# A change to a kernel

A Trainium2 kernel in raw Bass for eight cores. Each change is traced through the code before it is run; then its result is given, and at the end why.

## The inputs

From the reference program:

~~~python
D_MODEL = 1024
BATCH = 8
SEQ = 4096
DEPTH = 1
DEC_BATCH = 128
DEC_SEQ = 1
PAST_LEN = 16384
N_META = 16
MIX_WIDTH = D_MODEL
ATTN_WIDTH = MIX_WIDTH // 2
POOL_WIDTH = MIX_WIDTH - ATTN_WIDTH
HEAD_DIM = 64
N_HEADS = ATTN_WIDTH // HEAD_DIM
N_KV_HEADS = max(1, N_HEADS // 4)
GQA_GROUP = N_HEADS // N_KV_HEADS
WINDOW = 128
BLOCK = 128
SM_SCALE = HEAD_DIM ** -0.5
POOL_WINDOWS = (2, 4, 8, 16)
N_POOL_GROUPS = len(POOL_WINDOWS)
POOL_GROUP_WIDTH = POOL_WIDTH // N_POOL_GROUPS
POOL_STATE = max(POOL_WINDOWS) - 1
D_FF = ((8 * D_MODEL // 3 + 127) // 128) * 128
CONV_WIDTH = 3
CONV_STATE = CONV_WIDTH - 1
QKV_WIDTH = (N_HEADS + 2 * N_KV_HEADS) * HEAD_DIM
IN_WIDTH = QKV_WIDTH + POOL_WIDTH
RMS_EPS = 1e-6
F32 = jnp.float32
def setup_inputs(seed: int = 0) -> dict:
    key = jax.random.key(seed)
    ks = jax.random.split(key, 24)
    def nrm(k, shape, scale):
        return jax.random.normal(k, shape, F32) * scale
    def gain(k, shape):
        return 1.0 + nrm(k, shape, 0.05)
    return {
        'x_prompt': nrm(ks[0], (BATCH, SEQ, D_MODEL), 1.0),
        'x_sample': nrm(ks[1], (DEC_BATCH, DEC_SEQ, D_MODEL), 1.0),
        'cache_k': nrm(ks[2], (DEPTH, DEC_BATCH, WINDOW, N_KV_HEADS, HEAD_DIM), 1.0),
        'cache_v': nrm(ks[3], (DEPTH, DEC_BATCH, WINDOW, N_KV_HEADS, HEAD_DIM), 1.0),
        'state_pool': nrm(ks[4], (DEPTH, DEC_BATCH, POOL_STATE, POOL_WIDTH), 1.0),
        'state_conv': nrm(ks[5], (DEPTH, DEC_BATCH, CONV_STATE, 2 * D_FF), 1.0),
        'meta': nrm(ks[6], (N_META, D_MODEL), 1.0),
        'w_in': nrm(ks[7], (DEPTH, D_MODEL, IN_WIDTH), D_MODEL ** -0.5),
        'b_in': nrm(ks[8], (DEPTH, IN_WIDTH), 0.02),
        'sinks': nrm(ks[9], (DEPTH, N_HEADS), 1.0),
        'w_pool': nrm(ks[10], (DEPTH, N_POOL_GROUPS, POOL_GROUP_WIDTH, POOL_GROUP_WIDTH), POOL_GROUP_WIDTH ** -0.5),
        'pool_scale': 1.0 + nrm(ks[11], (DEPTH, POOL_WIDTH), 0.1),
        'g_attn_out': gain(ks[12], (DEPTH, ATTN_WIDTH)),
        'g_pool_out': gain(ks[13], (DEPTH, POOL_WIDTH)),
        'w_o': nrm(ks[14], (DEPTH, MIX_WIDTH, D_MODEL), MIX_WIDTH ** -0.5),
        'g_pre_mix': gain(ks[15], (DEPTH, D_MODEL)),
        'g_post_mix': gain(ks[16], (DEPTH, D_MODEL)),
        'g_pre_ffn': gain(ks[17], (DEPTH, D_MODEL)),
        'g_post_ffn': gain(ks[18], (DEPTH, D_MODEL)),
        'w_up': nrm(ks[19], (DEPTH, D_MODEL, 2 * D_FF), D_MODEL ** -0.5),
        'conv_w': nrm(ks[20], (DEPTH, CONV_WIDTH, 2 * D_FF), CONV_WIDTH ** -0.5),
        'conv_b': nrm(ks[21], (DEPTH, 2 * D_FF), 0.02),
        'w_down': nrm(ks[22], (DEPTH, D_FF, D_MODEL), D_FF ** -0.5),
    }
~~~

## The kernel

This version passes the check below. Parts that the changes do not touch are left out, as marked.

~~~python
import contextlib
import numpy as np
import concourse.bass as bass
import concourse.mybir as mybir
from concourse.bass_utils import run_bass_kernel_spmd
F32 = mybir.dt.float32
BF16 = mybir.dt.bfloat16
AF = mybir.ActivationFunctionType
ALU = mybir.AluOpType
AX = mybir.AxisListType
D = 1024
NIN = 1280
DFF = 2816
# ... lines 14 to 17 left out
NS = 16
# ... lines 19 to 25 left out
class Banks:
    def __init__(self):
        self.freed_by = {}
    def claim(self, bank, sem, value):
        before = self.freed_by.get(bank)
        self.freed_by[bank] = (sem, value)
        return before
def build_program():
# ... lines 34 to 42 left out
    d.ck = din("ck", [NS, 128, 128])
    d.cv = din("cv", [NS, 128, 128])
    d.spool = din("spool", [NS, 15, 512])
    d.sconv = din("sconv", [NS * 2, NUP])
# ... lines 47 to 73 left out
    d.k_sample = dout("k_sample", [NS, 128, 128])
    d.v_sample = dout("v_sample", [NS, 128, 128])
    d.pool_sample = dout("pool_sample", [NS, 15, 512])
    d.conv_sample = dout("conv_sample", [NS, 2, NUP])
    d.x1 = nc.dram_tensor("x1_scratch", [128, D], F32, kind="Internal").ap()
    with contextlib.ExitStack() as top:
        t = Names()
        s = Names()
        def sb(stack, name, shape, dtype):
            return stack.enter_context(nc.sbuf_tensor(name, list(shape), dtype))
        def ring(stack, name, shape, dtype, n):
            return [sb(stack, "%s%d" % (name, i), shape, dtype) for i in range(n)]
        def sem(name):
            return top.enter_context(nc.semaphore(name))
        t.ps = top.enter_context(nc.psum_tensor("ps", [128, 8, 512], F32))
# ... lines 89 to 92 left out
        t.stat = ring(top, "stat", [128, 8], F32, 8)
# ... lines 94 to 101 left out
        t.z = ring(top, "z", [128, D], F32, 2)
# ... lines 103 to 122 left out
        s.a_xb = sem("a_xb")
        s.a_xT = sem("a_xT")
        s.a_tr = sem("a_tr")
# ... lines 126 to 131 stand in the diff
        s.probs = sem("probs")
        s.qk = sem("qk")
        s.pt0_sb = sem("pt0_sb")
# ... lines 135 to 171 left out
        s.ident_ready = sem("ident_ready")
        s.win = sem("win")
        s.u0 = sem("u0")
# ... lines 175 to 180 stand in the diff
        s.p_zero = sem("p_zero")
        s.sd = sem("sd")
        s.es = sem("es")
# ... lines 184 to 189 left out
        s.g_sq = sem("g_sq")
        s.s_max = sem("s_max")
        s.s_exp = sem("s_exp")
# ... lines 193 to 199 stand in the diff
        s.rd = sem("rd")
        s.d_attns = sem("d_attns")
        s.win_sum = sem("win_sum")
# ... lines 203 to 253 left out
            t.b_v = sb(s1, "b_v", [128, 128], F32)
            t.b_k = sb(s1, "b_k", [128, 128], F32)
            t.g_post_mix_bc = sb(s1, "g_post_mix_bc", [128, D], F32)
            t.B = sb(s1, "B", [128, 8, 256], BF16)
# ... lines 258 to 269 left out
            t.kv_out = sb(s1, "kv_out", [128, 256], F32)
# ... lines 271 to 323 left out
        with contextlib.ExitStack() as s2:
# ... lines 325 to 329 left out
            t.ssq2 = ring(s2, "ssq_f", [128, 4], F32, 8)
# ... lines 331 to 362 left out
def bank(t, i):
    return t.ps[:, i, :]
def bank_bf(t, i):
    return t.ps[:, i, :].bitcast(BF16).rearrange("p (c t) -> p c t", c=8)
def mean_sq(e, t, s, st, out, in_, n, done):
    e.tensor_scalar(out=out, in0=in_, scalar1=1.0 / n, scalar2=EPS, op0=ALU.mult, op1=ALU.add).then_inc(done, 1)
ORD = list(range(1, 13)) + [0] + list(range(13, 33))
POS = {B: p for p, B in enumerate(ORD)}
NSLOT = len(ORD)
FIRST_CHUNKS = ("k", "q0", "q1", "q2", "q3", "u3", "u2", "u1", "u0")
CHUNKS = ("k", "q0", "q1", "u3", "u2", "u1", "u0", "q2", "q3")
PARTS = ((("k",), ("q0",), ("q1",)), (("u3",), ("u2",), ("u1",)), (("u0",), ("v1",), ("q2",)), (("q3",), ("v2", "v3"), ("v4",)))
GROUP_ORDER = (3, 2, 1, 0)
TRB, PTB, PVB = 0, 5, 6
PTBS = (PTB, TRB)
# ... lines 378 to 388 stand in the diff
    B = ORD[p]
    if B == 0 or super_of(B) == 8:
        return None, None
    return super_of(B) + 1, (B - 1) % 4
def norm_of_slot(p):
    B = ORD[p]
    return B + 8 if 0 < B <= 28 else None
def norm_after_slot(p):
    for n in range(p + 1, NSLOT):
        if norm_of_slot(n) is not None:
            return norm_of_slot(n) if norm_of_slot(p) is not None or p < 0 else None
# ... lines 400 to 402 left out
def ring_bank(st, key, sem, value):
    return take_bank(st, key, RING[len(st.ring) % 3], sem, value)
def take_bank(st, key, bk, sem, value):
    st.ring[key] = bk
    return bk, st.banks.claim(bk, sem, value)
def parts_of(p):
    sn, bi = next_super(p)
    return (sn, ((), (), ())) if sn is None else (sn, PARTS[bi])
def mix_pe(pe, t, s, st):
    claim = st.banks.claim
    def wait_bank(before):
        if before:
            pe.wait_ge(before[0], before[1])
    def a_tr(a):
        pe.wait_ge(s.a_xb, a + 1)
        wait_bank(claim(TRB, s.a_xT, a + 1))
        for c in range(8):
            ins = pe.transpose(out=bank_bf(t, TRB)[:, c, :], in_=t.xb[a % 2][:, c * 128:(c + 1) * 128], identity=t.ident_b[:])
        ins.then_inc(s.a_tr, 1)
    def project(sn, name, bk=None):
        c0 = {"k": 512}.get(name) if name == "k" else 128 * int(name[1]) + (768 if name[0] == "u" else 0)
        n = chunk_no(sn, name)
        pe.wait_ge(s.a_xT, 4 * sn + 1)
        bk, before = ring_bank(st, (sn, name), s.g_ev, n + 1) if bk is None else take_bank(st, (sn, name), bk, s.g_ev, n + 1)
        wait_bank(before)
        for c in range(8):
            ins = pe.matmul(out=bank(t, bk), lhsT=t.W_in[:, c, c0:c0 + 128], rhs=t.xT[sn % 2][:, c, :], start=(c == 0), stop=(c == 7))
        ins.then_inc(s.g_mm, 1)
    def values(B, bk=None):
        sn, bi = super_of(B), (B - 1) % 4
        pe.wait_ge(s.a_xT, B + 1)
        if bi == 2 and B > 4:
# ... lines 435 to 441 stand in the diff
        for c in range(8):
            ins = pe.matmul(out=bank(t, bk)[:, v0:v0 + c1 - c0], lhsT=t.xT[sn % 2][:, c, bi * 128:(bi + 1) * 128], rhs=t.W_in[:, c, c0:c1],
                            start=(c == 0), stop=(c == 7))
        ins.then_inc(s.v_mm, 1)
    def qk(p, half):
        B = ORD[p]
        if B > 0:
            sn, bi = super_of(B), (B - 1) % 4
            pe.wait_ge(s.g_ev, chunk_no(sn, ("q1", "q3")[half]) + 1)
# ... lines 451 to 459 left out
        for i in range(2):
            for g in range(2):
# ... lines 462 to 466 left out
                else:
                    ins = pe.matmul(out=bank(t, QKB[g])[:, i * 256:(i + 1) * 256], lhsT=t.qT[sn % 2][gs, ch, bi * 128:(bi + 1) * 128],
                                    rhs=t.kT[sn % 2][gs, bi * 128:bi * 128 + 256], start=False, stop=(i == 1))
# ... lines 470 to 477 left out
    def pv(p):
        B = ORD[p]
        if B > 0:
            pe.wait_ge(s.v_sb, B)
        pe.wait_ge(s.pt0_sb, p + 1)
        pe.wait_ge(s.pt1_sb, p + 1)
        wait_bank(claim(PVB, s.attn, p + 1))
        for half in range(2):
            for n in range(4):
                h = heads(half, n // 2)[n % 2]
                for kb in (1,) if B == 0 else (0, 1):
                    v = t.v0 if B == 0 or B + kb == 1 else t.v[(B - 1 + kb) % 12]
                    ins = pe.matmul(out=bank(t, PVB)[:, h * 64:(h + 1) * 64], lhsT=t.PT[half][:, 2 * n + kb, :],
                                    rhs=v[:, (h // 4) * 64:(h // 4 + 1) * 64], start=(kb == 0 or B == 0), stop=(kb == 1))
        ins.then_inc(s.pv, 1)
    def pool_mm(p):
        B = ORD[p]
# ... lines 495 to 497 left out
        else:
            pe.wait_ge(s.dd, 4 * super_of(B))
            dd = t.dd[super_of(B) % 2][:, :, ((B - 1) % 4) * 128:((B - 1) % 4 + 1) * 128]
        if p == 0:
            pe.wait_ge(s.wpool, 1)
        wait_bank(claim(PVB, s.mix_p, p + 1))
        for g in range(4):
            ins = pe.matmul(out=bank(t, PVB)[:, g * 128:(g + 1) * 128], lhsT=dd[:, g, :], rhs=t.W_pool[:, g, :], start=True, stop=True)
        ins.then_inc(s.pool_mm, 1)
    def e_tr(p):
        pe.wait_ge(s.mix_a, p + 1)
        pe.wait_ge(s.mix_p, p + 1)
        wait_bank(claim(PVB, s.mixT, p + 1))
        for c in range(8):
            ins = pe.transpose(out=bank_bf(t, PVB)[:, c, :], in_=t.mix_in[p % 2][:, c * 128:(c + 1) * 128], identity=t.ident_b[:])
        ins.then_inc(s.g_tr, 1)
    def wo(p, half):
        if half == 0:
# ... lines 516 to 522 stand in the diff
                            start=(c == 0), stop=(c == 7))
        ins.then_inc(s.wo_mm, 1)
    def sample(p):
# ... lines 526 to 532 left out
        elif k == 4:
# ... lines 534 to 541 left out
        elif k == 5:
# ... lines 543 to 545 left out
        elif k == 6:
# ... lines 547 to 553 left out
        elif k == 7:
# ... lines 555 to 557 left out
        elif k == 8:
# ... lines 559 to 565 left out
        elif k == 9:
# ... lines 567 to 569 left out
        elif p == POS[30]:
# ... lines 571 to 598 left out
    for i, c0 in enumerate((512, 0, 128, 256)):
# ... lines 600 to 618 left out
    for name in ("k", "q0", "q1", "q2", "q3"):
        project(1, name)
    a_tr(5)
    project(1, "u3")
# ... lines 623 to 629 left out
    for B in range(1, 5):
# ... lines 631 to 633 left out
    for p in range(NSLOT):
        sn, parts = parts_of(p)
        def part(i):
            for x in parts[i]:
                if x[0] == "v":
                    values(4 * (sn - 1) + int(x[1]), PARTB[i])
                else:
                    project(sn, x, PARTB[i])
        pt(p, 0)
        part(0)
        pt(p, 1)
        if p > 0:
            wo(p - 1, 0)
        pv(p)
        sample(p)
        if p + 1 < NSLOT:
            qk(p + 1, 1)
        pool_mm(p)
        if p > 0:
            wo(p - 1, 1)
        part(1)
        if norm_of_slot(p) is not None:
            a_tr(norm_of_slot(p))
        part(2)
        if p + 2 < NSLOT:
            qk(p + 2, 0)
        e_tr(p)
    wo(NSLOT - 1, 0)
    wo(NSLOT - 1, 1)
# ... lines 663 to 671 stand in the diff
        act.wait_ge(s.g_mm, n + 1)
        if name == "k":
            out, bias, scale = t.kT[sn % 2][:, 128:640], t.fm[:, 4:5], 1.0
        elif name[0] == "q":
            i = int(name[1])
            out, bias, scale = t.qT[sn % 2][:, i, :], t.fmq[:, i:i + 1], 0.125
        else:
            g = int(name[1])
            act.wait_ge(s.u_halo, sn)
            out, bias, scale = t.uT[:, g, HAL:HAL + 512], t.fm[:, 6 + g:7 + g], 1.0
        act.activation(out=out, in_=ps, func=AF.Identity, bias=bias, scale=scale).then_inc(s.g_ev, 1)
    def exps(p, half, js):
        B = ORD[p]
        k0 = 240 if B == 0 else 112 if B == 1 else 0
        for j in js:
            act.wait_ge(s.scores, 4 * p + 2 * half + j + 1)
            for i in range(2):
# ... lines 689 to 694 left out
                act.activation(out=t.P[half][:, n, k0:256], in_=bank(t, QKB[j])[:, i * 256 + k0:(i + 1) * 256], func=AF.Exp,
                               bias=t.nm[p % 2][:, h:h + 1], scale=1.0, accum_out=t.den[p % 2][:, h:h + 1]).then_inc(s.probs, 1)
    def sink_exp(p):
        act.wait_ge(s.sd, p + 1)
        act.activation(out=t.es[p % 2][:], in_=t.sd[p % 2][:], func=AF.Exp).then_inc(s.es, 1)
# ... lines 700 to 704 left out
    def f_sq_attn(p):
# ... lines 706 to 710 left out
        act.activation(out=t.mix_in[p % 2][:, 0:512], in_=t.attn[p % 2][:], func=AF.Square,
                       accum_out=t.ssq[2 + p % 2][:, 0:1]).then_inc(s.f_sq, 1)
    def f_sq_pool(p):
        act.wait_ge(s.pool_mm, p + 1)
        act.activation(out=t.mix_in[p % 2][:, 512:1024], in_=bank(t, PVB), func=AF.Square,
                       accum_out=t.ssq[2 + p % 2][:, 1:2]).then_inc(s.f_sq, 1)
    def mix_in_pool(p):
        act.wait_ge(s.f_rstd, p + 1)
        act.activation(out=t.mix_in[p % 2][:, 512:1024], in_=bank(t, PVB), func=AF.Copy,
                       scale=t.stat[2 + p % 2][:, 3:4]).then_inc(s.mix_p, 1)
    def g_sq(p, half):
# ... lines 722 to 727 left out
        act.activation(out=t.z[p % 2][:, half * 512:(half + 1) * 512], in_=bank(t, st.ring[("wo", p, half)]), func=AF.Square,
                       accum_out=t.ssq[4 + p % 2][:, half:half + 1]).then_inc(s.g_sq, 1)
    def sample(p):
# ... lines 731 to 734 left out
        elif k == 6:
            act.wait_ge(s.s_max, 1)
            act.activation(out=t.Pm[:], in_=t.Sall[:], func=AF.Exp, bias=t.sm[:, 2:3], scale=1.0, accum_out=t.sm[:, 3:4]).then_inc(s.s_exp, 1)
            act.activation(out=t.sm[:, 4:5], in_=t.sink_hb[:], func=AF.Exp, bias=t.sm[:, 2:3], scale=1.0).then_inc(s.s_exp, 1)
        elif k == 7:
            act.wait_ge(s.s_mm, 4)
            act.copy(out=t.PTs[:], in_=bank(t, TRB)[:, 0:128]).then_inc(s.s_pt, 1)
        elif k == 8:
# ... lines 743 to 747 left out
    for a in range(5):
        a_sq(a)
# ... lines 750 to 752 left out
    for g in range(4):
        ps = bank(t, 3)[:, g * 128:(g + 1) * 128]
        act.activation(out=t.U0[:, g, 16:32], in_=ps[:, 112:128], func=AF.Identity, bias=t.fm[:, 6 + g:7 + g], scale=1.0).then_inc(s.u0, 1)
        act.activation(out=t.us0[:, g, :], in_=ps[:, 0:16], func=AF.Identity, bias=t.fm[:, 6 + g:7 + g], scale=1.0).then_inc(s.u0, 1)
    act.wait_ge(s.z_mm, 2)
    act.wait_ge(s.q0_zero, 1)
    ps = bank(t, 4)[:, 0:128]
    act.activation(out=t.kT[1][:, 0:128], in_=ps, func=AF.Identity, bias=t.fm[:, 4:5], scale=1.0).then_inc(s.k_halo, 1)
    act.activation(out=t.k0m[:], in_=ps[:, 112:128], func=AF.Identity, bias=t.fm[:, 4:5], scale=1.0)
    act.activation(out=t.k0f[:], in_=ps[:, 0:16], func=AF.Identity, bias=t.fm[:, 4:5], scale=1.0).then_inc(s.k0f, 1)
    for i in range(4):
        ps = bank(t, 6)[:, 0:128] if i == 3 else bank(t, 4)[:, 128 * (i + 1):128 * (i + 2)]
        if i == 3:
            act.wait_ge(s.z_mm, 3)
        act.activation(out=t.q0T[:, i, :], in_=ps, func=AF.Identity, bias=t.fmq[:, i:i + 1], scale=0.125)
        for g in range(2):
# ... lines 769 to 787 stand in the diff
        sn, parts = parts_of(p)
        def part(i):
            for x in parts[i]:
                if x[0] != "v":
                    evacuate(sn, x)
        if p + 1 < NSLOT:
            exps(p + 1, 0, (0,))
        pt_evac(p)
        if p + 1 < NSLOT:
            exps(p + 1, 0, (1,))
        part(0)
        if p > 0:
            g_sq(p - 1, 0)
        if norm_after_slot(p) is not None:
            a_sq(norm_after_slot(p))
# ... lines 803 to 805 left out
        if p + 1 < NSLOT:
# ... lines 807 to 809 left out
        part(1)
        mix_in_pool(p)
        part(2)
        if p + 1 < NSLOT:
            sink_exp(p + 1)
    g_sq(NSLOT - 1, 0)
    g_sq(NSLOT - 1, 1)
def mix_dve(dve, t, s, st):
    def step(ins):
        st.dve += 1
        ins.then_inc(s.dve, 1)
        dve.wait_ge(s.dve, st.dve)
    def a_mean(a):
        dve.wait_ge(s.a_sq, a + 1)
        mean_sq(dve, t, s, st, t.stat[a % 2][:, 0:1], t.ssq[a % 2][:, 0:1], D, s.a_ms)
    def a_scale(a):
        dve.wait_ge(s.a_rstd, a + 1)
        if a > 32:
            dve.wait_ge(s.d_gpre, 16)
            dve.scalar_tensor_tensor(out=t.xb[a % 2][:], in0=t.x[a % 4][:], scalar=t.stat[a % 2][:, 1:2], in1=t.g_pre_ffn_bc[:],
                                     op0=ALU.mult, op1=ALU.mult).then_inc(s.a_xb, 1)
            return
        dve.tensor_scalar(out=t.xb[a % 2][:], in0=t.x[a % 4][:], scalar1=t.stat[a % 2][:, 1:2], scalar2=None,
                          op0=ALU.mult).then_inc(s.a_xb, 1)
    def a_evac(a):
        dve.wait_ge(s.a_tr, a + 1)
        if a == 0:
            out = t.x0T[:]
        else:
            sn, bi = super_of(a), (a - 1) % 4
            if sn > 2:
                dve.wait_ge(s.v_mm, 4 * (sn - 2))
            out = t.xT[sn % 2][:, :, bi * 128:(bi + 1) * 128]
        dve.tensor_copy(out=out, in_=bank_bf(t, TRB)).then_inc(s.a_xT, 1)
    def v_evac(B):
        dve.wait_ge(s.v_mm, B + 1 if B > 4 and (B - 1) % 4 == 1 else B)
# ... lines 846 to 857 stand in the diff
        h = heads(half, j)[0]
        dve.wait_ge(s.qk, 2 * p + half + 1)
        if p >= 2 and half == 0 and j == 0:
            dve.wait_ge(s.sd, p - 1)
            dve.wait_ge(s.probs, 8 * (p - 1))
        step(dve.tensor_reduce(out=t.mx[p % 2][:, h:h + 2], in_=bank(t, QKB[j]).rearrange("p (i k) -> p i k", i=2)[:, :, k0:256],
                               axis=AX.X, op=ALU.max))
        dve.tensor_scalar(out=t.nm[p % 2][:, h:h + 1], in0=t.mx[p % 2][:, h:h + 1], scalar1=-1.0, scalar2=t.nsink[:, h:h + 1],
                          op0=ALU.mult, op1=ALU.min)
        dve.tensor_scalar(out=t.nm[p % 2][:, h + 1:h + 2], in0=t.mx[p % 2][:, h + 1:h + 2], scalar1=-1.0, scalar2=t.nsink[:, h + 1:h + 2],
                          op0=ALU.mult, op1=ALU.min).then_inc(s.scores, 1)
# ... lines 869 to 871 left out
    def pt_evac(p):
# ... lines 873 to 875 left out
        dve.tensor_copy(out=t.PT[0][:], in_=bank_bf(t, PTB)).then_inc(s.pt0_sb, 1)
    def attn(p):
# ... lines 878 to 881 left out
        dve.tensor_tensor(out=t.attn[p % 2][:].rearrange("p (h e) -> p h e", h=8),
                          in0=bank(t, PVB).rearrange("p (h e) -> p h e", h=8),
# ... lines 884 to 888 left out
    def diff(sn, idx):
        w = 4 * (sn - 1) + idx
        g = GROUP_ORDER[idx]
        dve.wait_ge(s.win_sum, w + 1)
        if idx == 0 and sn > 2:
            dve.wait_ge(s.pool_mm, POS[4 * (sn - 2)] + 1)
        dve.scalar_tensor_tensor(out=t.dd[sn % 2][:, g, :], in0=t.win[w % 3][:, HAL:HAL + 512], scalar=1.0 / POOL_W[g],
                                 in1=t.uT[:, g, HAL:HAL + 512], op0=ALU.mult, op1=ALU.subtract).then_inc(s.dd, 1)
    def f_mean(p):
        dve.wait_ge(s.f_sq, 2 * p + 2)
        mean_sq(dve, t, s, st, t.stat[2 + p % 2][:, 0:2], t.ssq[2 + p % 2][:, 0:2], 512, s.f_ms)
    def mix_in_attn(p):
        dve.wait_ge(s.f_rstd, p + 1)
        dve.tensor_scalar(out=t.mix_in[p % 2][:, 0:512], in0=t.attn[p % 2][:], scalar1=t.stat[2 + p % 2][:, 2:3], scalar2=None,
                          op0=ALU.mult).then_inc(s.mix_a, 1)
    def mixT(p):
# ... lines 905 to 907 left out
        dve.tensor_copy(out=t.mixT[:], in_=bank_bf(t, PVB)).then_inc(s.mixT, 1)
# ... lines 909 to 911 left out
        step(dve.tensor_tensor(out=q[:, 2:3], in0=q[:, 0:1], in1=q[:, 1:2], op=ALU.add))
        mean_sq(dve, t, s, st, t.stat[4 + p % 2][:, 0:1], q[:, 2:3], D, s.g_ms)
    def z_out(p):
        dve.wait_ge(s.g_rstd, p + 1)
        if p == 0:
            dve.wait_ge(s.d_gpm, 16)
        for half in range(2):
            dve.scalar_tensor_tensor(out=t.z[p % 2][:, half * 512:(half + 1) * 512], in0=bank(t, st.ring[("wo", p, half)]),
                                     scalar=t.stat[4 + p % 2][:, 1:2], in1=t.g_post_mix_bc[:, half * 512:(half + 1) * 512],
                                     op0=ALU.mult, op1=ALU.mult).then_inc(s.z, 1)
    def sample(p):
# ... lines 923 to 941 left out
        elif k == 5:
# ... lines 943 to 945 left out
            dve.scalar_tensor_tensor(out=t.Sall[:, 0:128], in0=bank(t, TRB)[:, 0:128], scalar=0.125, in1=t.sbias[:, 0:128], op0=ALU.mult,
                                     op1=ALU.add).then_inc(s.s_all, 1)
# ... lines 948 to 965 left out
        elif k == 9:
# ... lines 967 to 969 left out
            for g in range(2):
                gs = slice(64 * g, 64 * g + 64)
                dve.scalar_tensor_tensor(out=t.o_hb[gs, :], in0=t.vn_hb[gs, :], scalar=t.Pm[gs, 128:129], in1=bank(t, TRB)[gs, 64 * g:64 * g + 64],
                                         op0=ALU.mult, op1=ALU.add).then_inc(s.s_out, 1)
        elif p == POS[30]:
# ... lines 975 to 984 left out
    def scale_wo(c):
        dve.wait_ge(s.d_wo[c % 4], 16 * (c // 4 + 1))
        dve.tensor_scalar(out=t.W_o[:, c, :], in0=t.stage[c % 4][:, 0:1024], scalar1=t.fm[:, 18 + c:19 + c], scalar2=None,
                          op0=ALU.mult).then_inc(s.wo_ready, 1)
    def norm(a):
        a_mean(a)
        a_scale(a)
        a_evac(a)
# ... lines 993 to 1001 left out
    a_mean(0)
    scale_win(0)
    a_scale(0)
    scale_win(1)
    a_evac(0)
    scale_win(2)
    scale_win(3)
    a_mean(1)
    scale_win(4)
    a_scale(1)
    scale_win(5)
# ... lines 1013 to 1021 stand in the diff
    a_mean(3)
    a_scale(3)
    a_evac(3)
    a_mean(4)
    dve.wait_ge(s.d_kvu, 16)
    dve.wait_ge(s.z_mm, 4)
    dve.tensor_tensor(out=t.z0[:, 0:256], in0=bank(t, PTB)[:, 0:256], in1=t.b_kvu[:, 0:256], op=ALU.add).then_inc(s.z0, 1)
    a_scale(4)
    dve.wait_ge(s.z_mm, 5)
    dve.tensor_tensor(out=t.z0[:, 256:768], in0=bank(t, 7), in1=t.b_kvu[:, 256:768], op=ALU.add).then_inc(s.z0, 1)
    a_evac(4)
    dve.wait_ge(s.z0, 1)
    dve.tensor_scalar(out=t.v0[:], in0=t.z0[:, 128:256], scalar1=t.meta_rows[:], scalar2=None, op0=ALU.mult)
    step(dve.tensor_copy(out=t.b_k[:], in_=t.b_kvu[:, 0:128]))
    dve.wait_ge(s.d_const, 80)
    dve.tensor_scalar(out=t.nsink[:], in0=t.sink_bc[:], scalar1=-1.0, scalar2=None, op0=ALU.mult).then_inc(s.fm, 1)
# ... lines 1038 to 1055 stand in the diff
        sn, parts = parts_of(p)
        B = ORD[p]
        bi = (B - 1) % 4 if B > 0 else None
        def part(i):
            for x in parts[i]:
                if x[0] == "v":
                    v_evac(4 * (sn - 1) + int(x[1]))
        if p + 1 < NSLOT:
            score(p + 1, 0, 0)
        pt_evac(p)
        if p > 0:
# ... lines 1067 to 1072 stand in the diff
        if p == 0:
# ... lines 1074 to 1082 stand in the diff
        f_mean(p)
        if sn is not None and bi == 2:
            diff(sn, 0)
        if sn is not None and bi == 3:
            diff(sn, 1)
        mix_in_attn(p)
        part(1)
        if p > 0:
# ... lines 1091 to 1105 stand in the diff
    return 16 * sum(2 if ORD[x] == 0 else 1 for x in range(p % 2, p + 1, 2))
def mix_pool(pool, d, t, s, st):
    def step(ins):
        st.pl += 1
        ins.then_inc(s.pl, 1)
        pool.wait_ge(s.pl, st.pl)
# ... lines 1112 to 1114 left out
    def a_pow(a):
        pool.wait_ge(s.a_ms, a + 1)
# ... lines 1117 to 1128 left out
    def den_sum(p):
        pool.wait_ge(s.probs, 8 * p + 8)
        pool.wait_ge(s.es, p + 1)
        pool.tensor_tensor(out=t.den[p % 2][:], in0=t.den[p % 2][:], in1=t.es[p % 2][:], op=ALU.add).then_inc(s.den, 1)
    def store(p):
        B = ORD[p]
        z = t.z[p % 2]
        pool.wait_ge(s.z, 2 * p + 2)
        if B == 0:
            pool.wait_ge(s.d_fillb, 32)
            pool.dma_start(out=d.x1[0:NS, :], in_=z[0:NS, :], accum_op=ALU.add).then_inc(s.d_z[p % 2], 16)
            pool.dma_start(out=d.x1[112:128, :], in_=z[112:128, :], accum_op=ALU.add).then_inc(s.d_z[p % 2], 16)
        else:
            sn = super_of(B)
            pool.wait_ge(s.d_fill[sn % 2], 16 * ((sn + 1) // 2))
            pool.dma_start(out=d.y_prompt[(B - 1) * 128:B * 128, :], in_=z[:], accum_op=ALU.add).then_inc(s.d_z[p % 2], 16)
    def sums(sn, idx):
# ... lines 1146 to 1151 left out
        R, X = t.win[w % 3], t.win_tmp
# ... lines 1153 to 1170 left out
    def block0_sums():
        pool.tensor_tensor(out=t.A0[:, :, 1:32], in0=t.U0[:, :, 1:32], in1=t.U0[:, :, 0:31], op=ALU.add).then_inc(s.sum0, 1)
        pool.wait_ge(s.sum0, 1)
        pool.tensor_tensor(out=t.B0[:, :, 3:32], in0=t.A0[:, 1:4, 3:32], in1=t.A0[:, 1:4, 1:30], op=ALU.add).then_inc(s.sum0, 1)
        pool.wait_ge(s.sum0, 2)
        pool.tensor_tensor(out=t.C0[:, :, 7:32], in0=t.B0[:, 1:3, 7:32], in1=t.B0[:, 1:3, 3:28], op=ALU.add).then_inc(s.sum0, 1)
        pool.wait_ge(s.sum0, 3)
        pool.tensor_tensor(out=t.E0[:, 15:32], in0=t.C0[:, 1, 15:32], in1=t.C0[:, 1, 7:24], op=ALU.add).then_inc(s.sum0, 1)
    def load_up_part(q, r):
        j0, j1 = WUP_GROUPS[q]
        hv, c = r // 4, 2 * (r % 4)
        c0, c1 = hv * DFF + j0 * 128, hv * DFF + j1 * 128
        pool.dma_start(out=t.W_up[q][:, c:c + 2, hv, :],
                       in_=d.w_up[c * 128:(c + 2) * 128, c0:c1].rearrange("(c p) n -> p c n", p=128)).then_inc(s.d_wup[q], 16)
# ... lines 1185 to 1209 left out
    pool.dma_start(out=t.Kc[:], in_=d.ck.rearrange("b k c -> k b c")).then_inc(s.d_kc, 16)
    for p in range(NSLOT):
        sn, bi = next_super(p)
        B = ORD[p]
# ... lines 1214 to 1218 left out
        if p + 1 < NSLOT:
# ... lines 1220 to 1222 left out
        if norm_after_slot(p) is not None:
# ... lines 1224 to 1226 left out
        if p + 1 < NSLOT:
            den_sum(p + 1)
        if p == 0:
            pool.dma_start(out=t.Vc[:], in_=d.cv.rearrange("b k c -> k b c")).then_inc(s.d_vc, 16)
        if sn is not None:
            if bi == 0:
                halos(sn)
            elif bi == 1:
                sums(sn, 0)
            elif bi == 2:
# ... lines 1237 to 1244 left out
        elif p >= 29:
            if p == 29:
                pool.wait_ge(s.v_mm, 32)
            load_up_part(2, 2 * (p - 29))
            load_up_part(2, 2 * (p - 29) + 1)
# ... lines 1250 to 1256 stand in the diff
    last = NSLOT - 1
    g_pow(last)
    store(last)
def mix_sp(sp, d, t, s, st):
    def load_x(a):
        if a >= 4:
            sp.wait_ge(s.a_xb, a - 3)
        sp.dma_start(out=t.x[a % 4][:], in_=d.xp[(a - 1) * 128:a * 128, :]).then_inc(s.d_x[a % 4], 16)
# ... lines 1265 to 1267 left out
        sp.dma_start(out=t.stage[c % 4][:], in_=d.w_in[c * 128:(c + 1) * 128, :]).then_inc(s.d_win[c % 4], 16)
    def load_wo(c):
        sp.wait_ge(s.win, 2 * (c + 5)) if c < 4 else sp.wait_ge(s.wo_ready, c - 3)
        sp.dma_start(out=t.stage[c % 4][:, 0:1024], in_=d.w_o[c * 128:(c + 1) * 128, :]).then_inc(s.d_wo[c % 4], 16)
    def prefill(sn):
        if sn > 2:
            sp.wait_ge(s.d_fill[sn % 2], 16 * ((sn - 1) // 2))
        sp.dma_start(out=d.y_prompt[(sn - 1) * 512:sn * 512, :], in_=d.xp[(sn - 1) * 512:sn * 512, :]).then_inc(s.d_fill[sn % 2], 16)
    load_win(0)
    load_win(1)
    sp.dma_start(out=t.ident_f[:], in_=d.c_ident).then_inc(s.d_ident, 16)
    sp.dma_start(out=t.rows[0:4, 0:64], in_=d.b_in[:, 0:256].rearrange("o (i e) -> (o i) e", i=4)).then_inc(s.d_rows, 16)
    sp.dma_start(out=t.rows[0:4, 64:128], in_=d.b_in[:, 256:512].rearrange("o (i e) -> (o i) e", i=4)).then_inc(s.d_rows, 16)
    sp.dma_start(out=t.rows[4:10, :], in_=d.b_in[:, 512:1280].rearrange("o (i e) -> (o i) e", i=6)).then_inc(s.d_rows, 16)
    sp.dma_start(out=t.rows[10:18, :], in_=d.g_pre_mix.rearrange("o (i e) -> (o i) e", i=8)).then_inc(s.d_rows, 16)
    sp.dma_start(out=t.rows[18:22, :], in_=d.g_attn.rearrange("o (i e) -> (o i) e", i=4)).then_inc(s.d_rows, 16)
    sp.dma_start(out=t.rows[22:26, :], in_=d.g_pool.rearrange("o (i e) -> (o i) e", i=4)).then_inc(s.d_rows, 16)
    sp.wait_ge(s.x_zero, 1)
    sp.dma_start(out=t.x[0][0:NS, :], in_=d.xs).then_inc(s.d_x[0], 16)
    sp.dma_start(out=t.x[0][112:128, :], in_=d.meta).then_inc(s.d_x[0], 16)
    load_win(2)
    load_win(3)
    load_x(1)
    for c in range(4, 8):
        load_win(c)
    sp.dma_start(out=t.b_kvu[:], in_=d.b_in[:, 512:1280].partition_broadcast(128)).then_inc(s.d_kvu, 16)
    for a in range(2, 5):
        load_x(a)
    sp.dma_start(out=t.sink_bc[:], in_=d.sinks.partition_broadcast(128)).then_inc(s.d_const, 16)
    sp.dma_start(out=t.wp_in[:].rearrange("p (g e) -> p g e", g=4), in_=d.w_pool.rearrange("(g c) e -> c g e", c=128)).then_inc(s.d_const, 16)
    sp.dma_start(out=t.ps_bc[:], in_=d.pool_scale.partition_broadcast(128)).then_inc(s.d_const, 16)
    sp.dma_start(out=t.b_v[:], in_=d.b_in[:, 640:768].partition_broadcast(128)).then_inc(s.d_const, 16)
    sp.dma_start(out=t.cinv[:], in_=d.c_cinv.rearrange("o (g t) -> o g t", g=4).partition_broadcast(128)).then_inc(s.d_const, 16)
    load_x(5)
    load_wo(0)
    load_x(6)
    load_wo(1)
    load_x(7)
    load_wo(2)
    load_x(8)
# ... lines 1308 to 1310 left out
    sp.dma_start(out=t.g_post_mix_bc[:], in_=d.g_post_mix.partition_broadcast(128)).then_inc(s.d_gpm, 16)
    for a in range(9, 13):
        load_x(a)
    prefill(1)
    sp.dma_start(out=d.x1[0:NS, :], in_=d.xs).then_inc(s.d_fillb, 16)
    sp.dma_start(out=d.x1[112:128, :], in_=d.meta).then_inc(s.d_fillb, 16)
    sp.dma_start(out=t.sel[0:120].rearrange("p t g b -> p (t g b)"), in_=d.c_sel).then_inc(s.d_spl, 16)
    for r in range(2):
        sp.dma_start(out=t.spl[0:120, r, :], in_=d.spool[r * 8:(r + 1) * 8].rearrange("b r c -> (b r) c")).then_inc(s.d_spl, 16)
    sp.dma_start(out=t.sbias[:], in_=d.c_sbias).then_inc(s.d_sbias, 16)
    for h in range(8):
        sp.dma_start(out=t.sink_hb[h * 16:(h + 1) * 16, :], in_=d.sinks[:, h:h + 1].partition_broadcast(16)).then_inc(s.d_sbias, 16)
    sp.wait_ge(s.z0, 2)
    for h in range(8):
        sp.dma_start(out=t.vn_hb[h * 16:(h + 1) * 16, :], in_=t.z0[0:NS, 128 + (h // 4) * 64:128 + (h // 4 + 1) * 64]).then_inc(s.d_hb, 16)
# ... lines 1326 to 1343 stand in the diff
    sp.wait_ge(s.d_z[POS[4] % 2], z_dmas(POS[4]))
    for a in range(33, 37):
        sp.wait_ge(s.a_xb, a - 3)
# ... lines 1347 to 1355 left out
MINI = NWIN * 4
# ... lines 1357 to 1360 left out
GV = ((0, 1), (2, 3))
# ... lines 1362 to 1372 left out
def ffn_pe(pe, t, s, st):
    claim = st.banks.claim
    def norm_tr(n):
        M = norm_rows(n)
        pe.wait_ge(s.n_xb, n - 3)
        before = claim(TR2[n % 2], s.n_xT, n - 3)
        pe.wait_ge(before[0], before[1])
# ... lines 1380 to 1383 left out
    def up(w, j):
# ... lines 1385 to 1388 left out
        for hv in range(2):
            bk = GV[k % 2][hv]
            before = claim(bk, s.conv, 4 * k + 3 + hv)
            pe.wait_ge(before[0], before[1])
# ... lines 1393 to 1396 left out
    def down(w, i, j0=0, j1=NJ):
        n = 4 * w + i
        M = tail_rows(n)
        for half in range(2):
            bk = tail_banks(n)[half]
            if j0 == 0:
                before = claim(bk, s.t_y, 2 * n + half + 1)
                pe.wait_ge(before[0], before[1])
# ... lines 1405 to 1413 left out
    def mini_up():
        for m in range(2):
            k = NWIN * NJ + m
            for hv in range(2):
                bk = GV[k % 2][hv]
                before = claim(bk, s.m_conv, 2 * m + hv + 1)
                pe.wait_ge(before[0], before[1])
# ... lines 1421 to 1425 left out
    def mini_down():
        pe.wait_ge(s.a_mul, NWIN * NJ + 2)
        for half in range(2):
            bk = tail_banks(MINI)[half]
            before = claim(bk, s.t_y, 2 * MINI + half + 1)
            pe.wait_ge(before[0], before[1])
# ... lines 1432 to 1464 left out
def ffn_act(act, t, s):
    def norm_sq(n):
        M = norm_rows(n)
# ... lines 1468 to 1470 left out
        act.activation(out=t.xb2[0:M, :], in_=t.x1_in[0:M, n % 2, :], func=AF.Square,
                       accum_out=t.ssq2[n % 4][0:M, 0:1]).then_inc(s.n_sq, 1)
# ... lines 1473 to 1485 left out
    def tail_sq(n, half):
        M = tail_rows(n)
        if half == 0 and n >= 2:
            act.wait_ge(s.d_y[n % 2], 16 * (n // 2))
        elif half == 0:
            act.wait_ge(s.d_z[n % 2], z_dmas(NSLOT - 1 - (NSLOT - 1 - n) % 2))
        act.wait_ge(s.dn_mm, 2 * n + half + 1)
        act.activation(out=t.ytmp[n % 2][0:M, half * 512:(half + 1) * 512], in_=bank(t, tail_banks(n)[half])[0:M, :],
                       func=AF.Square, accum_out=t.ssq2[4 + n % 4][0:M, half:half + 1]).then_inc(s.t_sq, 1)
# ... lines 1495 to 1524 left out
        for half in range(2):
# ... lines 1526 to 1528 left out
def ffn_dve(dve, t, s, st):
    def norm_mean(n):
        M = norm_rows(n)
        dve.wait_ge(s.n_sq, n - 3)
        mean_sq(dve, t, s, st, t.stat[n % 4][0:M, 0:1], t.ssq2[n % 4][0:M, 0:1], D, s.n_ms)
    def norm_scale(n, lo=0, hi=D):
        M = norm_rows(n)
# ... lines 1536 to 1540 left out
    def norm_evac(n):
        M = norm_rows(n)
# ... lines 1543 to 1546 left out
    def conv(w, j):
        k = w * NJ + j
        for i in (1, 0):
            for hv in range(2):
# ... lines 1551 to 1555 left out
                dve.scalar_tensor_tensor(out=c, in0=bank(t, GV[k % 2][hv])[:, i:i + WOUT], scalar=t.cwb[:, hv * NJ + j, i:i + 1],
                                         in1=c, op0=ALU.mult, op1=ALU.add).then_inc(s.conv, 1)
    def tail_mean(n):
        M = tail_rows(n)
# ... lines 1560 to 1562 left out
        dve.tensor_tensor(out=q[0:M, 2:3], in0=q[0:M, 0:1], in1=q[0:M, 1:2], op=ALU.add).then_inc(s.dve, 1)
        dve.wait_ge(s.dve, st.dve)
        mean_sq(dve, t, s, st, t.stat[4 + n % 4][0:M, 0:1], q[0:M, 2:3], D, s.t_ms)
    def tail_scale(n, half):
        M = tail_rows(n)
# ... lines 1568 to 1575 left out
    def mini_conv(m, hv):
        ch = hv * NJ + 11 * m
        P = mini_bank(t, m, hv)
        S = t.sc_sb2[:, ch:ch + 11, :].rearrange("p j (b i) -> p j i b", i=2)
# ... lines 1580 to 1583 left out
        def step(ins):
            st.dve += 1
            ins.then_inc(s.dve, 1)
            dve.wait_ge(s.dve, st.dve)
        dve.wait_ge(s.m_up, 2 * m + hv + 1)
        dve.wait_ge(s.a_mul, NWIN * NJ - 1 + m)
        step(dve.tensor_tensor(out=C, in0=P[:, :, 2:MCOLS], in1=weight(2, 32), op=ALU.mult))
# ... lines 1591 to 1594 left out
        dve.tensor_tensor(out=C, in0=C, in1=weight(3, 32), op=ALU.add).then_inc(s.m_conv, 1)
# ... lines 1596 to 1632 left out
def ffn_pool(pool, d, t, s, st):
    def norm_power(n):
        M = norm_rows(n)
# ... lines 1636 to 1638 left out
    def tail_power(n):
        M = tail_rows(n)
# ... lines 1641 to 1643 left out
    def store(n):
        M = tail_rows(n)
        y = t.ytmp[n % 2]
        pool.wait_ge(s.t_y, 2 * n + 2)
        if n == MINI:
            pool.wait_ge(s.d_ys, 16)
            pool.dma_start(out=d.y_prompt[SEQ - 16:SEQ, :], in_=y[0:16, :], accum_op=ALU.add).then_inc(s.d_y[n % 2], 16)
            pool.dma_start(out=d.y_sample, in_=y[16:32, :], accum_op=ALU.add).then_inc(s.d_y[n % 2], 16)
        else:
# ... lines 1653 to 1655 left out
            pool.dma_start(out=d.y_prompt[r:r + M, :], in_=y[0:M, :], accum_op=ALU.add).then_inc(s.d_y[n % 2], 16)
# ... lines 1657 to 1665 left out
    for hv in range(2):
        c0, c1 = hv * DFF + j0 * 128, hv * DFF + j1 * 128
        pool.dma_start(out=t.W_up[3][:, :, hv, :], in_=d.w_up[:, c0:c1].rearrange("(c p) n -> p c n", p=128)).then_inc(s.d_wup[3], 16)
# ... lines 1669 to 1699 left out
def ffn_sp(sp, d, t, s, st):
    def load_norm(n):
        if n >= 6:
            sp.wait_ge(s.n_xb, n - 5)
        M = norm_rows(n)
# ... lines 1705 to 1708 left out
        else:
            sp.dma_start(out=t.x1_in[0:M, n % 2, :], in_=d.y_prompt[row:row + M, :]).then_inc(s.d_x1in[n % 2], 16)
    sp.dma_start(out=t.g_post_ffn_bc[:], in_=d.g_post_ffn.partition_broadcast(128)).then_inc(s.d_gffn, 16)
# ... lines 1712 to 1724 stand in the diff
            if w == LAST - 1 and i == 3:
                load_norm(MINI)
            if w == LAST and i == 0:
                sp.wait_ge(s.n_xb, MINI - 3)
                rows = d.sconv.rearrange("r (j q e) -> q r j e", q=4, e=32)
# ... lines 1730 to 1734 left out
    cs = d.conv_sample[:, 1, :].rearrange("r (j q e) -> q r j e", q=4, e=32)
    for q in range(4):
        sp.dma_start(out=cp[q], in_=t.tm_sb[q * 32 + 14:q * 32 + 16]).then_inc(s.out, 16)
        sp.dma_start(out=cs[q], in_=t.tm_sb[q * 32 + 16:q * 32 + 32]).then_inc(s.out, 16)
# ... lines 1739 to 1768 left out
def kernel(x_prompt, x_sample, cache_k, cache_v, state_pool, state_conv, meta,
# ... lines 1770 to 1803 left out
    R = res.results
# ... lines 1805 to 1810 left out
    k_sample = np.concatenate([R[i]["k_sample"].reshape(NS, 128, 2, 64) for i in range(8)], 0)[None]
    v_sample = np.concatenate([R[i]["v_sample"].reshape(NS, 128, 2, 64) for i in range(8)], 0)[None]
    pool_sample = np.concatenate([R[i]["pool_sample"] for i in range(8)], 0)[None]
    conv_sample = np.concatenate([R[i]["conv_sample"] for i in range(8)], 0)[None]
    outs = (y_prompt, y_sample, k_prompt, v_prompt, pool_prompt, conv_prompt, k_sample, v_sample, pool_sample, conv_sample)
    return tuple(np.ascontiguousarray(o, dtype=np.float32) for o in outs)
~~~

## The check

Each version is built for the chip and then run in the instruction-level simulator with its race detector on. The run must end, and the outputs must be finite and agree with the reference within bounds. A version can fail by a data race, a semaphore race, a deadlock, NaN or inf, wrong values, a read of memory that it has not written, or a refusal by the build. The simulator fills memory that was never written with NaN and refuses most reads of bytes that still belong to an earlier tile.

## Change 1, to the kernel above

~~~diff
--- before.py
+++ after.py
@@ -126,6 +126,7 @@
         s.g_ev = sem("g_ev")
         s.g_mm = sem("g_mm")
         s.v_sb = sem("v_sb")
+        s.kv_rows = sem("kv_rows")
         s.v_mm = sem("v_mm")
         s.k_halo = sem("k_halo")
         s.d_bias = sem("d_bias")
@@ -175,6 +176,7 @@
         s.z_mm = sem("z_mm")
         s.z0 = sem("z0")
         s.d_x = [sem("d_x0"), sem("d_x1"), sem("d_x2"), sem("d_x3")]
+        s.a_ms = sem("a_ms")
         s.a_sq = sem("a_sq")
         s.u_halo = sem("u_halo")
         s.scores = sem("scores")
@@ -193,7 +195,6 @@
         s.u0_zero = sem("u0_zero")
         s.q0_zero = sem("q0_zero")
         s.k0f = sem("k0f")
-        s.a_ms = sem("a_ms")
         s.a_rstd = sem("a_rstd")
         s.d_gpre = sem("d_gpre")
         s.den = sem("den")
@@ -378,11 +379,17 @@
 QKB = (3, 4)
 RING = (1, 2, 7)
 WOB = (1, 2)
-PARTB = (2, PTB, 7)
+PARTB = (7, PTB, 7)
 def super_of(B):
     return (B - 1) // 4 + 1
 def chunk_no(s, name):
     return 9 * (s - 1) + (FIRST_CHUNKS if s == 1 else CHUNKS).index(name)
+def wo_bank(p, half):
+    if p < 28:
+        return WOB[half]
+    return (PTB, PVB)[half] if p == NSLOT - 1 else (7, 1, 2)[(2 * (p - 28) + half) % 3]
+def late(p):
+    return p >= 29
 def v_column(B):
     return 128 if B > 4 and (B - 1) % 4 == 2 else 0
 def next_super(p):
@@ -435,7 +442,7 @@
             st.ring[("v", B)] = bk
             claim(bk, s.v_sb, B)
         else:
-            bk, before = ring_bank(st, ("v", B), s.v_sb, B) if bk is None else take_bank(st, ("v", B), bk, s.v_sb, B)
+            bk, before = ring_bank(st, ("v", B), s.v_sb, B) if bk is None else take_bank(st, ("v", B), bk, *((s.kv_rows, 2) if B == 32 else (s.v_sb, B)))
             wait_bank(before)
         c0, c1 = (512, 768) if B == 32 else (640, 768)
         v0 = v_column(B)
@@ -516,7 +523,7 @@
             pe.wait_ge(s.mixT, p + 1)
         if p == 0 and half == 0:
             pe.wait_ge(s.wo_ready, 8)
-        bk, before = take_bank(st, ("wo", p, half), (WOB if p < NSLOT - 1 else (PTB, PVB))[half], s.z, 2 * p + half + 1)
+        bk, before = take_bank(st, ("wo", p, half), wo_bank(p, half), s.z, 2 * p + half + 1)
         wait_bank(before)
         for c in range(8):
             ins = pe.matmul(out=bank(t, bk), lhsT=t.mixT[:, c, :], rhs=t.W_o[:, c, half * 512:(half + 1) * 512],
@@ -663,9 +670,12 @@
 def mix_act(act, d, t, s, st):
     def a_sq(a):
         act.wait_ge(s.d_x[a % 4], 16 * (a // 4 + 1 + (a % 4 == 0) + (a == 33)))
-        if a >= 2:
+        if 2 <= a < 9:
+            act.wait_ge(s.a_ms, a - 1)
+        elif a >= 9:
             act.wait_ge(s.a_tr, a - 1)
-        act.activation(out=t.xb[a % 2][:], in_=t.x[a % 4][:], func=AF.Square, accum_out=t.ssq[a % 2][:, 0:1]).then_inc(s.a_sq, 1)
+        out = t.mix_in[a % 2][:] if a < 9 else t.xb[a % 2][:]
+        act.activation(out=out, in_=t.x[a % 4][:], func=AF.Square, accum_out=t.ssq[a % 2][:, 0:1]).then_inc(s.a_sq, 1)
     def evacuate(sn, name):
         n = chunk_no(sn, name)
         ps = bank(t, st.ring[(sn, name)])
@@ -769,19 +779,21 @@
             gs = slice(64 * g, 64 * g + 64)
             act.activation(out=t.q0z[gs, 4 * g + i, :], in_=ps[gs, 0:16], func=AF.Identity, bias=t.fm[gs, i:i + 1],
                            scale=1.0).then_inc(s.q0z, 1)
-    for name in ("k", "q0", "q1"):
-        evacuate(1, name)
+    evacuate(1, "k")
+    evacuate(1, "q0")
     a_sq(5)
-    for name in ("q2", "q3", "u3"):
-        evacuate(1, name)
+    evacuate(1, "q1")
+    evacuate(1, "q2")
     a_sq(6)
+    evacuate(1, "q3")
+    evacuate(1, "u3")
     exps(0, 0, (0, 1))
+    a_sq(7)
     evacuate(1, "u2")
-    a_sq(7)
     exps(0, 1, (0, 1))
-    sink_exp(0)
     evacuate(1, "u1")
     a_sq(8)
+    sink_exp(0)
     evacuate(1, "u0")
     a_sq(9)
     for p in range(NSLOT):
@@ -846,12 +858,12 @@
         ps = bank(t, st.ring[("v", B)])[:, v_column(B):]
         if B > 12:
             dve.wait_ge(s.pv, POS[B - 11] + 1)
-        if B == 32:
-            step(dve.tensor_tensor(out=t.kv_out[:, 128:256], in0=ps[:, 128:256], in1=t.b_v[:], op=ALU.add))
-            step(dve.tensor_tensor(out=t.kv_out[:, 0:128], in0=ps[:, 0:128], in1=t.b_k[:], op=ALU.add))
-            dve.tensor_copy(out=t.v[B % 12][:], in_=t.kv_out[:, 128:256]).then_inc(s.v_sb, 1)
-        else:
-            dve.tensor_tensor(out=t.v[B % 12][:], in0=ps[:, 0:128], in1=t.b_v[:], op=ALU.add).then_inc(s.v_sb, 1)
+        c0 = 128 if B == 32 else 0
+        dve.tensor_tensor(out=t.v[B % 12][:], in0=ps[:, c0:c0 + 128], in1=t.b_v[:], op=ALU.add).then_inc(s.v_sb, 1)
+    def kv_rows():
+        ps = bank(t, st.ring[("v", 32)])
+        dve.tensor_tensor(out=t.kv_out[:, 128:256], in0=ps[:, 128:256], in1=t.b_v[:], op=ALU.add).then_inc(s.kv_rows, 1)
+        dve.tensor_tensor(out=t.kv_out[:, 0:128], in0=ps[:, 0:128], in1=t.b_k[:], op=ALU.add).then_inc(s.kv_rows, 1)
     def score(p, half, j):
         B = ORD[p]
         k0 = 240 if B == 0 else 112 if B == 1 else 0
@@ -1013,9 +1025,9 @@
     a_evac(1)
     scale_win(6)
     scale_win(7)
-    a_mean(2)
     dve.wait_ge(s.row_tr, 2)
     dve.tensor_copy(out=t.cwb[:].rearrange("p c i -> p i c"), in_=bank(t, PTB)[:, 0:176].rearrange("p (i c) -> p i c", i=4)).then_inc(s.cw_sb, 1)
+    a_mean(2)
     step(dve.tensor_reduce(out=t.meta_rows[:], in_=t.ident_f[:, 112:128], axis=AX.X, op=ALU.add))
     a_scale(2)
     a_evac(2)
@@ -1038,18 +1050,30 @@
     dve.tensor_tensor(out=t.W_pool[:].rearrange("p g e -> p (g e)"), in0=t.wp_in[:], in1=t.ps_bc[:], op=ALU.mult).then_inc(s.wpool, 1)
     dve.wait_ge(s.wpool, 1)
     dve.wait_ge(s.fm, 3)
-    for a in range(5, 9):
-        a_mean(a)
-        scale_wo(2 * a - 10)
-        a_scale(a)
-        scale_wo(2 * a - 9)
-        if a == 8:
-            for B in range(1, 5):
-                v_evac(B)
-        a_evac(a)
-        if a < 7:
-            for j in range(2):
-                score(0, a - 5, j)
+    a_mean(5)
+    a_scale(5)
+    scale_wo(0)
+    a_evac(5)
+    a_mean(6)
+    a_scale(6)
+    for j in range(2):
+        score(0, 0, j)
+    scale_wo(1)
+    scale_wo(2)
+    a_evac(6)
+    a_mean(7)
+    a_scale(7)
+    for j in range(2):
+        score(0, 1, j)
+    scale_wo(3)
+    a_evac(7)
+    a_mean(8)
+    a_scale(8)
+    for B in range(1, 5):
+        v_evac(B)
+    a_evac(8)
+    for c in range(4, 8):
+        scale_wo(c)
     a_mean(9)
     diff(1, 0)
     for p in range(NSLOT):
@@ -1067,6 +1091,8 @@
             mixT(p - 1)
         if p + 1 < NSLOT:
             score(p + 1, 0, 1)
+        if p > 1 and late(p - 1):
+            z_out(p - 2)
         if norm_of_slot(p) is not None:
             a_scale(norm_of_slot(p))
         recip(p)
@@ -1074,9 +1100,13 @@
             diff(1, 1)
             diff(1, 2)
         if bi == 0:
+            if p > 0:
+                diff(super_of(B), 2)
             diff(super_of(B), 3)
         attn(p)
         sample(p)
+        if p == 28:
+            kv_rows()
         if p + 1 < NSLOT:
             score(p + 1, 1, 0)
             score(p + 1, 1, 1)
@@ -1091,15 +1121,14 @@
             g_mean(p - 1)
         if norm_of_slot(p) is not None:
             a_evac(norm_of_slot(p))
+        part(2)
+        if p > 0 and not late(p):
+            z_out(p - 1)
         if norm_after_slot(p) is not None:
             a_mean(norm_after_slot(p))
-        if p > 0:
-            z_out(p - 1)
-        if sn is not None and bi == 3:
-            diff(sn, 2)
-        part(2)
     last = NSLOT - 1
     mixT(last)
+    z_out(last - 1)
     g_mean(last)
     z_out(last)
 def z_dmas(p):
@@ -1250,7 +1279,7 @@
         if p == POS[30]:
             pool.wait_ge(s.pp_sb, 1)
             pool.dma_start(out=d.pool_prompt, in_=t.pp_sb[0:15, :]).then_inc(s.out_p, 16)
-            pool.wait_ge(s.v_sb, 32)
+            pool.wait_ge(s.kv_rows, 2)
             pool.dma_start(out=d.k_prompt, in_=t.kv_out[:, 0:128]).then_inc(s.out_p, 16)
             pool.dma_start(out=d.v_prompt, in_=t.kv_out[:, 128:256]).then_inc(s.out_p, 16)
             st.out_p += 3
@@ -1326,18 +1355,16 @@
     sp.dma_start(out=d.k_sample[:, 127, :], in_=t.z0[0:NS, 0:128]).then_inc(s.d_new, 16)
     sp.dma_start(out=d.v_sample[:, 127, :], in_=t.z0[0:NS, 128:256]).then_inc(s.d_new, 16)
     sp.dma_start(out=d.pool_sample[:, 14, :], in_=t.z0[0:NS, 256:768]).then_inc(s.d_new, 16)
+    load_x(13)
     prefill(2)
-    load_x(13)
-    load_x(14)
-    prefill(3)
-    for a in range(15, 33):
+    for a in range(14, 33):
         if a == 21:
             sp.wait_ge(s.s_out, 2)
             for h in range(8):
                 sp.dma_start(out=t.attn0[0:NS, h * 64:(h + 1) * 64], in_=t.o_hb[h * 16:(h + 1) * 16, :]).then_inc(s.d_attns, 16)
         load_x(a)
-        if a % 4 == 0 and a // 4 <= 8:
-            prefill(a // 4) if a // 4 > 3 else None
+        if a in (17, 19, 21, 24, 27, 30):
+            prefill((17, 19, 21, 24, 27, 30).index(a) + 3)
     sp.wait_ge(s.pool_mm, POS[0] + 1)
     sp.dma_start(out=t.g_pre_ffn_bc[:], in_=d.g_pre_ffn.partition_broadcast(128)).then_inc(s.d_gpre, 16)
     sp.wait_ge(s.d_z[POS[0] % 2], z_dmas(POS[0]))
@@ -1712,13 +1739,14 @@
     sp.wait_ge(s.d_z[0], z_dmas(NSLOT - 1))
     sp.wait_ge(s.d_z[1], z_dmas(NSLOT - 2))
     sp.dma_start(out=d.y_sample, in_=d.x1[0:NS, :]).then_inc(s.d_ys, 16)
-    sp.dma_start(out=d.k_sample[:, 0:127, :], in_=d.ck[:, 1:128, :]).then_inc(s.out, 16)
-    sp.dma_start(out=d.v_sample[:, 0:127, :], in_=d.cv[:, 1:128, :]).then_inc(s.out, 16)
-    sp.dma_start(out=d.pool_sample[:, 0:14, :], in_=d.spool[:, 1:15, :]).then_inc(s.out, 16)
-    st.out += 3
-    sp.dma_start(out=d.conv_sample[:, 0, :], in_=d.sconv.rearrange("(b i) c -> b i c", i=2)[:, 1, :]).then_inc(s.out, 16)
-    st.out += 1
     for w in range(NWIN):
+        if w == 1:
+            sp.dma_start(out=d.k_sample[:, 0:127, :], in_=d.ck[:, 1:128, :]).then_inc(s.out, 16)
+            sp.dma_start(out=d.v_sample[:, 0:127, :], in_=d.cv[:, 1:128, :]).then_inc(s.out, 16)
+            sp.dma_start(out=d.pool_sample[:, 0:14, :], in_=d.spool[:, 1:15, :]).then_inc(s.out, 16)
+            st.out += 3
+            sp.dma_start(out=d.conv_sample[:, 0, :], in_=d.sconv.rearrange("(b i) c -> b i c", i=2)[:, 1, :]).then_inc(s.out, 16)
+            st.out += 1
         for i in range(4):
             if w < LAST:
                 load_norm(4 * w + 4 + i)
~~~

### Trace

1. The diff in order.
- New semaphore `kv_rows`; the `a_ms` declaration moves.
- `PARTB` goes from (2, PTB, 7) to (7, PTB, 7). New `wo_bank` and `late`: W_o banks rotate over 7, 1, 2 from p = 28.
- `values(32)` claims its bank as freed by (`kv_rows`, 2).
- `a_sq` for a < 9 uses `mix_in[a % 2]` as scratch and waits on `a_ms`.
- The ACT startup order changes.
- `v_evac(32)` writes only `t.v`. New `kv_rows()` fills `kv_out`.
- DVE startup: `a_mean(2)` moves, and norms 5 to 8, the scores and `scale_wo` are reordered.
- DVE loop: `z_out` is delayed for late slots, `diff(sn, 2)` moves to the next slot, `kv_rows()` is called at p == 28, and `part(2)` comes earlier.
- Pool waits on `kv_rows` instead of `v_sb`.
- SP moves the prefills among the loads, and four cache copies move to w == 1.

2. `a_sq` scratch. Does dropping the `a_tr` wait leave `xb` open? `a_scale(a)` is now the only early writer of `xb[a % 2]`. On DVE, `a_evac(a-2)` with `dve.wait_ge(s.a_tr, a-1)` precedes it: `a_evac(5)` is before `a_scale(7)`, and `a_evac(6)` before `a_scale(8)`. Closed. `ssq[a % 2]` is protected by `a_ms >= a-1`, which is `a_mean(a-2)`. That value also implies `a_sq(a-2)` finished, so the two scratch writes to one `mix_in` are ordered. `a_mean(8)` waits for `a_sq` 9 before any `attn(0)`, so later uses of `mix_in` on the attn chain follow.

3. ACT and DVE startup. Is there a cycle? `a_sq(5)` needs `a_ms` 4, from `a_mean(3)`. `a_sq(6)` needs 5, `a_sq(7)` needs 6 and `a_sq(8)` needs 7 (`a_mean(6)`); each is earlier on DVE. `score(0,0)` now follows `a_scale(6)`; this only releases PE sooner. `score(0,1)` follows `a_scale(7)`, which needs `a_sq(7)`, placed after `exps(0,0)` and before `exps(0,1)`. No cycle among these engines. Pool's startup order, with `den_sum(0)` and the early `a_pow` calls, is left out, so that side cannot be judged.

4. `scale_wo`. `load_wo(4)` to `load_wo(7)` wait `wo_ready` 1 to 4. `scale_wo(0)` to `scale_wo(3)` run before `a_evac(7)`, so those values arrive before `scale_wo(4)` waits for its load. `scale_wo(3)` needs `load_wo(3)`, which follows `load_x(8)`; that waits `a_xb` 5, from `a_scale(4)`. Closed.

5. `a_mean(2)` now follows the wait on `row_tr` 2. `a_sq(4)` waits `a_ms` 3; formerly it waited `a_tr` 3, which came still later than the same `row_tr` wait. Nothing is newly blocked there.

6. `kv_rows`. Which slot computes v for B = 32? `ORD` is 1..12, 0, 13..32, so `POS[28]` is 28. At p = 28, `super_of(28)` = 27 // 4 + 1 = 7, `next_super` gives (8, 3), and `PARTS[3]` is (q3), (v2, v3), (v4). v4 is `values(4 * 7 + 4)` = `values(32)`, in `part(2)` with `PARTB[2]` = bank 7. On PE in slot 28 the order is q3 into bank 7, `pv(28)`, `sample`, `qk(29,1)`, `pool_mm(28)`, `wo(27,1)`, `part(1)`, `a_tr(36)`, then `part(2)` with `values(32)`.

7. Where does DVE read it? In slot 28 the order is `attn(p)`, `sample(p)`, `if p == 28: kv_rows()`, scores of slot 29, `f_mean`, `mix_in_attn`, `part(1)`, `a_evac`, `part(2)`. The function is two `tensor_tensor` instructions reading `ps[:, 128:256]` and `ps[:, 0:128]` of bank 7, with no wait at all. The only wait for that matmul is `dve.wait_ge(s.v_mm, ...)` in `v_evac(32)`, in `part(2)`, after `kv_rows()` on the same queue.

8. Could an earlier DVE wait imply that `values(32)` is done? `attn(28)` depends on `pv(28)`, which PE issues well before `values(32)`. No printed wait on that path carries `v_mm` 32. So the read is not ordered after the write.

9. Could the reverse order be forced, making it merely wrong data? `values(32)` waits for the previous claim on bank 7, which is q3 with (`g_ev`, n+1), raised by ACT. `pool_mm(28)` takes PVB after (`attn`, 29), raised before `kv_rows()`. `wo(27,1)` uses bank 2, freed by the z of slot 26, raised earlier. `values(30)` uses PTB. `a_tr(36)` waits `a_xb` 37 from `a_scale(36)`, earlier in slot 28. None of these printed waits observes `kv_rows` or a DVE instruction behind it. The PE write to bank 7 and the DVE reads are therefore unordered both ways. ACT's read of q3 in bank 7 is also unordered with the DVE reads. The Trainium skill says that two engines on one PSUM bank and quadrant collide, reads against reads included, and that PSUM must be guarded by bank.

10. What follows: `kv_rows` reaches 2 early, so `wo(28,0)` on bank 7 and Pool's `pool.wait_ge(s.kv_rows, 2)` pass. On the likely timing `kv_out` holds q3 projections plus the biases, so `k_prompt` and `v_prompt` would also be wrong. `t.v` for B = 32 is still right, through `v_evac`'s own wait. The early increments also mean `wo(28,0)` does not hang on this semaphore.

11. Late `z_out`. Slots up to 28 run `z_out(p-1)`; slot 30 runs `z_out(28)`, slot 31 `z_out(29)`, slot 32 `z_out(30)`, and the tail 31 and 32. Each runs once, in order. Banks are 28: 7, 1; 29: 2, 7; 30: 1, 2; 31: 7, 1. `wo(29,1)` waits z of `wo(28,0)`, in DVE slot 30 before `attn(30)`. Pool's place for `store(p-1)` is left out, so its order against these is unread.

12. `diff(sn, 2)` runs at the next slot with bi == 0, before `diff(sn, 3)`, and p = 0 is excluded because `diff(1, 2)` already ran. It still precedes that super's pool matmuls, which wait on `dd`. The prefills for 3 to 8 follow `load_x` of 17, 19, 21, 24, 27, 30, each well ahead of its stores. The cache copies keep the same `out` total.

13. Weighing: the fault in steps 6 to 9 lies in printed lines and holds on every schedule. An unordered access to PSUM bank 7 is what a race detector should report first, with wrong `k_prompt` and `v_prompt` behind it. A hang through unseen Pool order is a lesser possibility. The forecast is a failure by data race.

Verdict before the run: it fails with a data race (chance of passing: 4 in 100).

### Result

The version failed with a data race.

~~~text
PsumBankConflict: PSUM bank conflict (core 0): DVE READ(ps) and the earlier Activation READ(ps) both use PSUM bank 7, partitions 0-31, and nothing orders them: the earlier instruction is Activation instruction #576 and engine DVE is only synchronized with Activation instructions through #573.
Prior Instruction I-6011 : ACT Activation out=[dt.bfloat16@qT0_set+1536:[[2048, 128], [1, 512]]] in=[dt.float32@ps_set+3584:[[4096, 128], [1, 512]], dt.float32@fmq_set+3:[[4, 128], [1, 1]], 0.125, 0] func=ActivationFunctionType.Identity  update:S[g_ev]++1
Current Instruction I-7952 : DVE TensorTensor out=[dt.float32@kv_out_set+128:[[256, 128], [1, 128]]] in=[dt.float32@ps_set+3712:[[4096, 128], [1, 128]], dt.float32@b_v_set:[[128, 128], [1, 128]]] op=AluOpType.add  update:S[kv_rows]++1
~~~

## Trying a fix

Steps 7 and 9 found this: I-7952 is the first `kv_rows()` read of bank 7, I-6011 the ACT evacuation of q3. `kv_rows()` must follow `v_evac(32)`'s wait, yet precede `attn(29)`, since PE puts `wo(28, 0)`, waiting `kv_rows` 2, before `pv(29)`. The end of slot 28 fits.

~~~diff
--- before.py
+++ after.py
@@ -1106,6 +1106,4 @@
         attn(p)
         sample(p)
-        if p == 28:
-            kv_rows()
         if p + 1 < NSLOT:
             score(p + 1, 1, 0)
@@ -1123,4 +1121,6 @@
             a_evac(norm_of_slot(p))
         part(2)
+        if p == 28:
+            kv_rows()
         if p > 0 and not late(p):
             z_out(p - 1)
~~~

The wait for `v_mm` 32 in `v_evac(32)` now precedes both `kv_rows` reads; `values(32)` itself waited for q3's `g_ev`, so ACT is ordered too. The two reads need nothing further, and `wo(28, 0)` is still released before slot 29 needs `pv(29)`. The remaining risk is a second fault, likely in Pool's left-out order of `store` and power steps against the late `z_out`. A pass is expected. Chance of passing: 88 in 100.

The patched version passed the check.

The run confirms both reads ordered after `v_mm` 32, with no deadlock; the patched version was not run on a chip. The patch cures the fault and keeps the split, `v_sb` rising first. It gives up `kv_rows()`'s early place, ahead of `score(29, 1, 0)` and `score(29, 1, 1)`. "must follow `v_evac(32)`'s wait" is too strict: a `v_mm` wait inside `kv_rows()` would also order the reads. That `attn(29)` waits for `pv(29)` rests on left-out lines.

## Why change 1 failed

The rule that decides the case is the PSUM page of the Trainium skill: two engines on one bank and quadrant must be ordered, reads against reads included. Before the change the `kv_out` writes stood inside `v_evac(32)`, behind its `v_mm` wait; q3 then went to bank 2, and bank 7 was last held by slot 27's q2, whose `g_ev` the matmul counted there had waited for, so one wait covered both PE and ACT. The new `PARTB` puts q3 into bank 7 ahead of `values(32)`, and `kv_rows()` reads that bank before the wait, which gives the reported pair.

On a chip, overlapping reads raise the collision error.

The trace in hindsight. The trace's forecast was right. Steps 7 and 9 decided it, and step 9 names the reported pair in "ACT's read of q3 in bank 7".
Step 7 is too wide in "The only wait for that matmul is": Pool also has `pool.wait_ge(s.v_mm, 32)` at p == 29. It is only DVE's sole wait.
Step 3's "this only releases PE sooner" is false: `score(0, 0, j)` used to precede `a_mean(6)` and now stands behind `a_scale(6)`'s wait.
Step 4's place for `load_wo(3)` rests on left-out lines, and step 9 does not see all waits of `qk(29,1)`.
The patched version settles the Pool-order doubts of steps 3 and 11 for the simulator. Step 10's wrong values were not observed, since the run stopped at the conflict.

To carry over. When a PSUM evacuation is split off into a separate call, check that its engine is already ordered there after the producing matmul and after the other engines' earlier accesses to that bank. If the call then moves later, check which matmuls claim that bank before it.
